# A change to a kernel

A Trainium2 kernel in raw Bass. Each change is traced through the code before it is run; then its result is given, and at the end why.

## The inputs

From the reference program:

~~~python
D_MODEL = 1024
BATCH = 1
SEQ = 256
DEPTH = 2
HEAD_DIM = 64
N_Q_A = 16
N_KV_A = 2
GROUP_A = N_Q_A // N_KV_A
WINDOW = 128
BLOCK = 128
N_H_B = 16
ROT_DIM = HEAD_DIM // 4
ROPE_THETA = 500000.0
D_FF = -(-8 * D_MODEL // (3 * 256)) * 256
N_MIXERS = 2
N_A = (DEPTH + 1) // 2
N_B = DEPTH // 2
QKV_A = (N_Q_A + 2 * N_KV_A) * HEAD_DIM
QKV_B = 3 * N_H_B * HEAD_DIM
EPS = 1e-6
DEPTH_2 = 1
D_MIX = D_MODEL
D_A = D_MIX // 2
D_B = D_MIX - D_A
N_HEADS_A = 8
HEAD_DIM_A = D_A // N_HEADS_A
N_GROUPS_B = 8
GROUP_DIM_B = D_B // N_GROUPS_B
CHUNK = 128
CONV_WIDTH = 31
D_IN = 2 * D_A + 2 * D_B
D_FF_2 = -(-8 * D_MODEL // (3 * 256)) * 256
N_MOD = 6
_drawn_inputs = setup_inputs
def setup_inputs(seed=0):
    out = dict(first_inputs(seed))
    for name, value in second_inputs(seed + 1).items():
        if name != "x":
            out[name + "_2"] = value
    return out
def setup_inputs(seed=0):
    import zlib
    import numpy as np
    out = dict(_drawn_inputs(seed))
    spreads = {}
    factors = {'ada_b': 3.793,
     'norm1_g': 4.121,
     'q_norm_a': 8.0,
     'k_norm_a': 8.0,
     'sinks_a': 6.178,
     'b_in_2': 6.057,
     'a_ln_g_2': 18.811,
     'a_ln_b_2': 43.473,
     'b_conv_b_2': 4.953,
     'b_gn_g_2': 7.866,
     'b_gn_b_2': 40.211,
     'out_norm_a_g_2': 3.547,
     'out_norm_b_g_2': 2.994,
     'a_spatial_b_2': 4.201,
     'norm2_g_2': 4.137,
     'ada_f_b_2': 2.717}
    for name, (base, spread) in spreads.items():
        noise = np.random.default_rng([zlib.crc32(name.encode()), seed]).standard_normal(out[name].shape)
        drawn = base * np.exp(spread * noise) if base else spread * noise
        out[name] = __import__('jax').numpy.asarray(drawn.astype(out[name].dtype))
    for name, factor in factors.items():
        out[name] = (out[name] * factor).astype(out[name].dtype)
    return out
~~~

## The kernel

This version passes the check below. Parts that the changes do not touch are left out, as marked.

~~~python
from contextlib import ExitStack
import numpy as np
import concourse.bass as bass
from concourse import mybir
F32 = mybir.dt.float32
F32R = mybir.dt.float32r
BF16 = mybir.dt.bfloat16
I32 = mybir.dt.int32
ALU = mybir.AluOpType
ACT = mybir.ActivationFunctionType
AX_X = mybir.AxisListType.X
P = 128
D = 1024
T = 256
KT = D // P
HD = 64
DFF = 2816
FT = DFF // P
FG = FT // 2
DA = 512
CONV = 31
PE_TAPS = 18
DIAGS = 8
EPS = 1e-6
THETA = 500000.0
ROT = HD // 4
SCALE = HD ** -0.5
NEG = -1e30
UNITS = [("qkv_a", 5), ("wo_a", 4), ("gu0", 22), ("dn0", 11), ("qkv_b", 12), ("wo_b", 4), ("gu1", 22),
         ("dn1", 11), ("w_in", 8), ("w_out", 4), ("gu2", 22), ("dn2", 11)]
BANKS = [("qkv_a", 2), ("wo_a", 2), ("gu0", 11), ("dn0", 3), ("qkv_b", 6), ("wo_b", 2), ("gu1", 11),
         ("dn1", 3), ("w_in", 4), ("w_out", 2), ("gu2", 11), ("dn2", 3)]
def starts(counts):
    at, out = 0, {}
    for name, n in counts:
# ... lines 36 to 42 stand in the diff
DN_BLOCKS = [17, 30, None]
QKV_B_BLOCKS = [21, 22, 23]
QKV_B_COLS = [0, 1024, 2048, 512, 1536, 2560]
MIX_BLOCK = 34
MODS_BY_NORM = [4, 10, 16, 22, 28, 34, 40]
MODS_BY_OUT = [6, 18, 30]
MODS_BY_DOWN = [12, 24, 36]
QA_GROUPS = [[0], [1, 2, 3, 4], [5, 6, 7, 8]]
QA_ROWS = [8, 0, 1, 2, 3, 4, 5, 6, 7]
QA_PRODUCT = [0, 4, 5, 6, 7, 0, 1, 2, 3]
ROWS = [("ada_b", 96), ("ada_b_2", 48), ("ada_f_b", 16), ("norm2_g", 16), ("norm1_g_2", 8),
        ("norm2_g_2", 8), ("norm_f_g", 8), ("b_in_2", 16), ("b_conv_b_2", 4), ("b_gn_g_2", 4),
        ("b_gn_b_2", 4), ("out_norm_a_g_2", 4), ("out_norm_b_g_2", 4), ("gap", 20),
        ("norm1_g", 16), ("q_norm_a", 1), ("k_norm_a", 1), ("b_conv_w_2", 4 * CONV)]
COL = starts(ROWS)
N_ROWS = sum(n for _, n in ROWS)
ROW_TILES = -(-N_ROWS // P)
ROWS_IN_TILE = [P, COL["gap"] - P, P, N_ROWS - 3 * P]
EARLY_ROWS, LATE_ROWS = (0, 2), (1, 3)
def row_pieces():
    out = []
    for name, n in ROWS:
        r = 0
        while r < n:
            at = COL[name] + r
            k = min(n - r, P - at % P)
            out.append((name, r, k, at // P, at % P))
            r += k
    return [piece for piece in out if piece[0] != "gap"]
def row_dmas(tiles):
    return sum(2 if name in ("q_norm_a", "k_norm_a") else 1 for name, _, _, tile, _ in row_pieces() if tile in tiles)
KEPT = [("ident", P), ("rot", P), ("blk", P), ("ones", P), ("tneg", P), ("oneg", P), ("cols", 8)]
TEMP = [("swap", P), ("mask_a", 3 * P), ("mask_b", P)]
K0 = starts(KEPT)
K_W = sum(n for _, n in KEPT)
T0 = starts(TEMP)
T_W = sum(n for _, n in TEMP)
C_INVF, C_ROPE, C_KEEP, C_EPS, C_HALFPI, C_ONE = range(6)
def constants():
    k = np.zeros((P, K_W), np.float32)
# ... lines 83 to 88 left out
    for base in (0, HD):
# ... lines 90 to 99 left out
    for base in (0, HD):
# ... lines 101 to 122 left out
def build(nc, a, out):
    ctx = ExitStack()
    with ctx:
# ... lines 126 to 151 left out
        with s1:
# ... lines 153 to 163 left out
            QA = sb("QA", [P, 9, T], F32, s1)
# ... lines 165 to 170 left out
            QN = sb("QN", [P, 4, T], F32, s1)
# ... lines 172 to 250 left out
        qb_ev, sb_z, sb_zp, sb_az, sb_ex, sb_ln, sb_sp, sb_e, sb_a, sb_o = (
            sem(n) for n in ("qb_ev", "sb_z", "sb_zp", "sb_az", "sb_ex", "sb_ln", "sb_sp", "sb_e", "sb_a", "sb_o"))
# ... lines 253 to 267 left out
        qkv_b_src, wo_b_src = kp(a["wqkv_b"][0]), kp(a["wo_b"][0])
# ... lines 269 to 294 left out
        def _(sp):
# ... lines 296 to 307 left out
            def ada_block(b):
                ada_load(ada_src[b // 12], 512 * (b % 12), b)
# ... lines 310 to 314 left out
            def load_square(base, k, src, col, half=None):
                unit_free(base, k)
                s, t0 = slot(base, k), 4 * (k % 2 if half is None else half)
                for q in range(2):
                    sp.dma_start(RAW[:, s, 1024 * q:1024 * q + 1024].rearrange("p (t n) -> p t n", t=2),
                                 src[:, t0 + 2 * q:t0 + 2 * q + 2, col:col + 512]).then_inc(landed[s], 16)
# ... lines 321 to 326 left out
            def load_down(layer, base, k, row, i=0):
                rows = [row, row + 1]
                unit_free(base, k, i)
                s = slot(base, k)
                for q in range(2):
                    sp.dma_start(RAW[:, s, 1024 * q:1024 * q + 1024].rearrange("p (t n) -> p t n", t=1),
                                 down_src[layer][:, bass.ds(rows[q], 1), :]).then_inc(landed[s], 16)
            def feed_forward(layer):
                base, (b0, steps) = U0[f"gu{layer}"], GU_BLOCKS[layer]
                def step(i, before, first):
                    b = b0 + before
                    for k in range(4):
                        load_gate_up(layer, base + 4 * before, k, i * 512 + (512 * before + 256 * (k // 2)), i)
                        if k % 2 == 1:
                            col = i * 512 + 512 * (first % 12 + b - first)
                            ada_load(ada_src[first // 12], col, b, i, (k // 2,))
                step(0, 0, b0)
                before = 0 if layer == 2 else 1
                with sp.Fori(1 - before, 5 - before) as i:
                    step(i, before, b0 + 1)
                for k in range(2):
                    load_gate_up(layer, base + 20, k, 5 * 512)
                base, b0 = U0[f"dn{layer}"], DN_BLOCKS[layer]
                for k in range(2):
                    load_down(layer, base, k, 2 * k)
                if 5 in steps:
                    ada_block(GU_BLOCKS[layer][0] + 5)
                with sp.Fori(0, 2) as i:
                    for k in range(2, 6):
                        load_down(layer, base, k, i * 8 + 2 * k, i)
                        if k % 2 == 1 and b0 is not None:
                            b = b0 + k // 4
                            ada_load(ada_src[b // 12], i * 1024 + 512 * (b % 12), b, i * 2)
                load_down(layer, base, 10, 20)
            for b in range(len(EARLY)):
                for h in range(2):
                    sp.dma_start(EARLY[b][:, 4 * h:4 * h + 4, :],
                                 ada_src[0][:, 4 * h:4 * h + 4, 512 * b:512 * b + 512]).then_inc(early_landed[b][h], 16)
                if b == 0:
                    sp.dma_start(XTOK, a["x"][0].rearrange("(m p) d -> p m d", p=P)).then_inc(x_in, 16)
            unit_free(U0["qkv_a"], 0)
            for q in range(2):
                sp.dma_start(RAW[:, 0, 1024 * q:1024 * q + 1024].rearrange("p (t n) -> p t n", t=4),
                             qkv_a_src[:, 4 * q:4 * q + 4, D:D + 256]).then_inc(landed[0], 16)
            for k in range(3):
                load_square(U0["qkv_a"], 1 + k, qkv_a_src, 512 * (k // 2), k % 2)
            ada_block(4)
            load_square(U0["qkv_a"], 4, qkv_a_src, 512, 1)
            for k in range(3):
                load_square(U0["wo_a"], k, wo_a_src, 512 * (k // 2))
            ada_block(5)
            load_square(U0["wo_a"], 3, wo_a_src, 512)
            for b in range(6, 11):
# ... lines 380 to 389 stand in the diff
            for g in range(4):
                if g == 3:
                    ada_block(MIX_BLOCK)
                for k in range(2):
                    load_square(U0["w_in"], 2 * g + k, in_src, IN_COLS[g])
            for k in range(4):
                load_square(U0["w_out"], k, out_src, 512 * (k % 2), 1 - k // 2)
            feed_forward(2)
            for m in range(2):
                sp.wait_ge(o_copied, 2 * m + 2)
                sp.dma_start(out[0, m * P:(m + 1) * P, :], OUT[:, m, :]).then_inc(o_stored, 16)
            sp.wait_ge(o_stored, 32)
        @block.gpsimd
        def _(pool):
            pool.wait_ge(x_in, 16)
            pool.dma_start(CTMP[:, :], a["temp"]).then_inc(misc_in, 16)
            for h in range(2):
                pool.dma_start(SINK[:, h, :], a["sinks_a"][0].partition_broadcast(P)).then_inc(misc_in, 16)
            load_rows(pool, LATE_ROWS, late_rows_in)
            pool.wait_ge(w_used, U0["w_in"])
            pool.dma_start(WSP[:, :, :], a["a_spatial_w_2"][0].rearrange("h t s -> t h s")).then_inc(mx_in, 16)
            pool.dma_start(TRIL[:, :], a["tril"]).then_inc(mx_in, 16)
            for e in range(2):
                pool.dma_start(BSB[HD * e:HD * e + HD, :, :],
                               a["a_spatial_b_2"][0].rearrange("(j e) t -> e j t", e=2)[e].partition_broadcast(HD)).then_inc(mx_in, 16)
            pool.dma_start(LNG[:, :], a["a_ln_g_2"][0].partition_broadcast(P)).then_inc(mx_in, 16)
            pool.dma_start(LNB[:, :], a["a_ln_b_2"][0].partition_broadcast(P)).then_inc(mx_in, 16)
            pool.dma_start(BV[:, :], a["b_in_2"][0, DA:2 * DA].partition_broadcast(P)).then_inc(mx_in, 16)
        @block.scalar
        def _(act):
            act.dma_start(CONST[:, :], a["kept"]).then_inc(const_in, 16)
            act.dma_start(POSI[:, :], a["positions"][0].partition_broadcast(P)).then_inc(pos_in, 16)
            def high(base, k, i=0):
                s = slot(base, k)
                act.wait_ge(landed[s], landed_by(base, k, i))
                if base + k >= 4:
                    act.wait_ge(w_used, base + k - 3 + 4 * i)
                act.activation(WH[:, s, :], RAW[:, s, :], ACT.Copy).then_inc(h_ready, 1)
            def wait_tile(stage, group, n, last_unit):
                if n < 2:
# ... lines 430 to 432 left out
            def norm(n, before=None):
# ... lines 434 to 439 left out
                if before is not None:
# ... lines 441 to 506 left out
            def qa_take(i):
# ... lines 508 to 517 left out
                rows = QA[:, 8, :] if i == 0 else QN[:, i % 4, :]
                gain = vc("k_norm_a" if i == 0 else "q_norm_a", 0)
                act.activation(rows, M[:, QA_PRODUCT[i], :], ACT.Copy, scale=gain).then_inc(qa_gain, 1)
# ... lines 521 to 581 left out
            base = U0["qkv_b"]
            def qb_copy(g):
                if g % 3 < 2:
                    dst, at = (QB, KB)[g % 3], 4 * (g // 3)
                    for n in range(4):
                        wait_tile("qkv_b", g, n, base + 2 * g + 1)
                        act.activation(dst[:, at + n, :], M[:, 4 * (g % 2) + n, :], ACT.Copy,
                                       scale=SCALE if g % 3 == 0 else 1.0).then_inc(qb_ev, 1)
                else:
                    for m in range(2):
                        if m == 0:
                            act.wait_ge(bank_done, BD["qkv_b"] + g + 1)
                        else:
                            act.wait_ge(w_used, base + 2 * g + 2)
                        at = 512 * (g // 3)
                        act.activation(VB[:, m, at:at + 512], MB[:, 2 * (g % 2) + m, :], ACT.Copy).then_inc(qb_ev, 1)
            def sb_softplus(h):
                act.wait_ge(sb_az, h + 1)
                act.activation(AZ[:, h % 3, :], AZ[:, h % 3, :], ACT.Exp).then_inc(sb_ex, 1)
                act.wait_ge(sb_ex, h + 1)
                act.activation(AZ[:, h % 3, :], AZ[:, h % 3, :], ACT.Ln, bias=cc(C_ONE)).then_inc(sb_ln, 1)
            def sb_weights(h):
                act.wait_ge(sb_e, h + 1)
                if h >= 2:
                    act.wait_ge(sb_o, h - 1)
                act.activation(AB[:, h % 2, :], AB4[:, 1 + h % 2, 0:384], ACT.Exp).then_inc(sb_a, 1)
            def sb_high(t):
                act.wait_ge(sb_o, 2 * t + 2)
                act.activation((OH if t < 4 else XH)[:, t, :], AUX[:, 0, :], ACT.Copy).then_inc(hh_ready, 1)
            high(base, 0)
            high(base, 1)
            norm(2)
            act.preload_act_table_set("natural_log_exp_and_others")
            high(base, 2)
            high(base, 3)
            high(base, 4)
            high(base, 5)
            qb_copy(0)
            high(base, 6)
            high(base, 7)
            qb_copy(1)
            high(base, 8)
            qb_copy(2)
            sb_softplus(0)
            sb_softplus(1)
            for h in range(16):
                if h % 2 == 0 and h >= 2:
                    sb_high((h - 2) // 2)
                sb_weights(h)
                if h == 2:
                    qb_copy(3)
                if h == 5:
# ... lines 634 to 643 stand in the diff
            high(base, 0)
            high(base, 1)
            norm(4)
            high(base, 2)
            high(base, 3)
            act.preload_act_table(ACT.Sigmoid)
            act.wait_ge(mx_wt_t, 1)
            for q in range(2):
                act.activation(WT[:, 4 * q:4 * q + 4, :], AB4[:, q, :].rearrange("p (h t) -> p h t", h=4), ACT.Copy).then_inc(mx_wt, 1)
            def diagonal(k, slot_, i=0):
                w = COL["b_conv_w_2"] + slot_ % 4
                act.activation(WSP[:, slot_, :], IDENT, ACT.Copy, scale=VC[:, bass.ds(k * 4 + w, 1)]).then_inc(dg_ready, 1)
            for q in range(DIAGS):
                diagonal(q // 4, q)
            high(base, 4)
            high(base, 5)
            for j in range(4):
                wait_tile("w_in", 0, j, base + 1)
                act.activation(SG[:, j, :], M[:, j, :], ACT.Sigmoid, bias=vc("b_in_2", 12 + j)).then_inc(mx_sg, 1)
            high(base, 6)
            high(base, 7)
            with act.Fori(1, PE_TAPS // 2) as i:
                for q in range(DIAGS):
                    act.wait_ge(dg_used, i * DIAGS + (q - DIAGS + 1))
                    diagonal(i * 2 + q // 4, q)
            act.preload_act_table(ACT.Sqrt)
            for j in range(4):
                act.wait_ge(gn_c, j + 1)
                act.activation(TMP[:, 4 + j, :], CV[:, j, :], ACT.Square).then_inc(gn_sq, 1)
            act.wait_ge(gn_var, 1)
            act.activation(GSTD[:, :], AUX[:, 5, 0:16], ACT.Sqrt, bias=cc(C_EPS)).then_inc(gn_std, 1)
            act.preload_act_table(ACT.Gelu)
            high(U0["w_out"], 0)
            for m in range(2):
                act.wait_ge(v_x, m + 1)
                act.activation(VN[:, m, :], VX[:, m, :], ACT.Gelu, accum_out=VST[:, m, 0:1]).then_inc(v_g, 1)
            high(U0["w_out"], 1)
            for m in range(2):
                act.wait_ge(v_c, m + 1)
                act.activation(VN[:, m, :], VX[:, m, :], ACT.Square, accum_out=VST[:, m, 2:3]).then_inc(v_s2, 1)
# ... lines 684 to 717 left out
        def _(dve):
            GAINS = [("norm1_g", 0), ("norm2_g", 0), ("norm1_g", 8), ("norm2_g", 8), ("norm1_g_2", 0),
                     ("norm2_g_2", 0), ("norm_f_g", 0)]
            def low(base, k, i=0):
                s = slot(base, k)
                dve.wait_ge(h_ready, base + k + 1 + 4 * i)
                dve.tensor_tensor(WL[:, s, :], RAW[:, s, :], WH[:, s, :], ALU.subtract).then_inc(l_ready, 1)
            def ada_sum(b, second, i=0, rows=range(KT)):
                for kt in rows:
                    w = EARLY[b if b < len(EARLY) else 0][:, kt, :]
                    scale = COND[:, KT * second + kt:KT * second + kt + 1]
                    if b < len(EARLY):
                        if kt % 4 == 0:
                            dve.wait_ge(early_landed[b][kt // 4], 16)
                    elif kt % 4 == 0:
                        dve.wait_ge(a_landed[kt // 4], 16 * (b + 1 - len(EARLY)) + 16 * i)
                    acc = ACC[:, acc_slot(b), :]
                    if kt == 0 and b >= len(EARLY):
                        dve.wait_ge(acc_red, b + i)
                    elif kt == 0 and b >= 2:
                        dve.wait_ge(acc_red, b - 1)
                    if kt == 0:
                        dve.tensor_scalar(acc, w, scale, None, ALU.mult).then_inc(a_chain, 1)
                    else:
                        dve.wait_ge(a_chain, 8 * b + kt + 8 * i)
                        dve.scalar_tensor_tensor(out=acc, in0=w, scalar=scale, in1=acc,
                                                 op0=ALU.mult, op1=ALU.add).then_inc(a_chain, 1)
            def ada_bias(b, i=0):
                dve.wait_ge(acc_red, b + 1 + i)
                at = bass.ds(i * 4 + 4 * b, 4)
                dve.tensor_tensor(MOD[:, at], ADP, VC[:, at], ALU.add).then_inc(mod_ready, 1)
# ... lines 749 to 781 left out
            def feed_forward(layer, before):
                base, m0 = U0[f"gu{layer}"], FT * layer
                b0, steps = GU_BLOCKS[layer]
# ... lines 785 to 801 left out
                norm(2 * layer + 1)
                low(base, 2)
                low(base, 3)
                ada_sum(b0, int(b0 >= 24))
                with dve.Fori(1, 5) as i:
                    low(base, 0, i)
                    low(base, 1, i)
                    products(i - 1, 0)
                    ada_bias(b0, i - 1)
                    ada_sum(b0, second, i, rows=range(0, 4))
                    product_lows(i - 1, 0)
                    low(base, 2, i)
                    products(i - 1, 1)
                    low(base, 3, i)
                    product_lows(i - 1, 1)
                    ada_sum(b0, second, i, rows=range(4, 8))
                low(base, 20)
                low(base, 21)
                products(4, 0)
                ada_bias(b0 + 4)
                product_lows(4, 0)
                base = U0[f"dn{layer}"]
                low(base, 0)
                products(4, 1)
                low(base, 1)
                product_lows(4, 1)
                if 5 in steps:
                    ada_sum(b0 + 5, second)
                products(5, 0)
                product_lows(5, 0)
                b0 = DN_BLOCKS[layer]
                with dve.Fori(0, 2) as i:
                    low(base, 2, i)
                    low(base, 3, i)
                    if b0 is not None:
                        ada_bias(b0 - 1, i * 2)
                        ada_sum(b0, layer, i * 2)
                    low(base, 4, i)
                    low(base, 5, i)
                    if b0 is not None:
                        ada_bias(b0, i * 2)
                        ada_sum(b0 + 1, layer, i * 2)
                low(base, 10)
                if b0 is not None:
                    ada_bias(b0 + 3)
            def add_down(layer):
                for j in range(KT):
                    if j < KT - 2:
                        dve.wait_ge(bank_done, BD[f"dn{layer}"] + j // 2 + 1)
                    else:
                        dve.wait_ge(w_used, U0[f"dn{layer}"] + 11)
                    add_tile(layer, 5, j, MODS_BY_DOWN[layer])
            def add_out(stage, layer, g):
                last = U0[stage] + (2 + g if stage == "wo_b" else 2 * g + 1)
                for n in range(4):
                    wait_tile(stage, g, n, last)
                    add_tile(layer, 2, 4 * g + n, MODS_BY_OUT[layer])
            dve.wait_ge(const_in, 16)
            dve.tensor_copy(IDB[:, :], IDENT).then_inc(masks_ready, 1)
            dve.wait_ge(pos_in, 16)
            A0, A1, A2, A3 = (ANG[:, q, :] for q in range(4))
            dve.tensor_copy(A3, POSI[:, :]).then_inc(ang_v, 1)
            dve.wait_ge(ang_v, 1)
            dve.tensor_scalar(A0, A3, cc(C_INVF), None, ALU.mult).then_inc(ang_v, 1)
            dve.wait_ge(ang_v, 2)
            dve.tensor_scalar(A1, A0, float(1 / (2 * np.pi)), ROUND, ALU.mult, ALU.add).then_inc(ang_v, 1)
            dve.wait_ge(ang_v, 3)
            dve.tensor_scalar(A2, A1, -ROUND, None, ALU.add).then_inc(ang_v, 1)
            for q, part in enumerate(two_pi_parts()):
                dve.wait_ge(ang_v, 4 + q)
                src, dst = (A0, A1) if q % 2 == 0 else (A1, A0)
                dve.scalar_tensor_tensor(out=dst, in0=A2, scalar=-part, in1=src, op0=ALU.mult, op1=ALU.add).then_inc(ang_v, 1)
            dve.wait_ge(ang_v, 8)
            dve.tensor_scalar(A0, A0, 3.1415925, -3.1415925, ALU.min, ALU.max).then_inc(ang_v, 1)
            dve.wait_ge(ang_v, 9)
            dve.scalar_tensor_tensor(out=A1, in0=A0, scalar=-1.0, in1=A0, op0=ALU.mult, op1=ALU.min).then_inc(ang_v, 1)
            dve.wait_ge(cond_ready, 1)
            ada_sum(0, 0)
            dve.wait_ge(vc_ready, len(EARLY_ROWS))
            for b in range(1, 4):
                ada_sum(b, 0)
                ada_bias(b - 1)
            low(U0["qkv_a"], 0)
            ada_bias(3)
            dve.wait_ge(ang_s, 2)
            dve.tensor_scalar(COS[:, :], COS[:, :], cc(C_ROPE), cc(C_KEEP), ALU.mult, ALU.add).then_inc(trig_ready, 1)
            dve.tensor_scalar(vc("q_norm_a", 0), vc("q_norm_a", 0), SCALE, None, ALU.mult).then_inc(gain_ready, 1)
            norm(0)
# ... lines 890 to 921 left out
            ada_sum(4, 0, rows=range(0, 4))
# ... lines 923 to 925 left out
            ada_sum(4, 0, rows=range(4, 8))
            low(base, 4)
            ada_bias(4)
            ada_sum(5, 0)
            qa_group(1)
            low(U0["wo_a"], 0)
            ada_bias(5)
# ... lines 933 to 978 left out
            for b in range(8):
                if b + 1 < 8:
                    sa_divide(b + 1)
                if b == 1:
                    qa_recip(2)
                if b + 2 < 8:
                    sa_max(b + 2)
                if b % 2 == 0 and b > 0:
                    ada_bias(5 + b // 2)
                half = KT // 2 * (b % 2)
                ada_sum(6 + b // 2, 0, rows=range(half, half + KT // 2))
                attn_low(1, b)
                if b in (1, 3, 5):
                    low(U0["wo_a"], (b + 1) // 2)
            ada_bias(9)
            ada_sum(10, 0)
            add_out("wo_a", 0, 0)
            def before_ffn_a():
                ada_bias(10)
                add_out("wo_a", 0, 1)
            feed_forward(0, before_ffn_a)
            base = U0["qkv_b"]
            def sb_abs(h):
                z = AB4[:, 1 + h % 2, 0:384]
                dve.wait_ge(sb_z, h + 1)
                if h >= 3:
                    dve.wait_ge(sb_sp, h - 2)
                dve.tensor_scalar(ZP[:, h % 3, :], z, 0.0, None, ALU.max).then_inc(sb_zp, 1)
                dve.wait_ge(sb_zp, h + 1)
                dve.scalar_tensor_tensor(out=AZ[:, h % 3, :], in0=ZP[:, h % 3, :], scalar=-2.0, in1=z,
                                         op0=ALU.mult, op1=ALU.add).then_inc(sb_az, 1)
            def sb_plus(h):
                dve.wait_ge(sb_ln, h + 1)
                if h >= 3:
                    dve.wait_ge(sb_e, h - 2)
                dve.tensor_tensor(SP[:, h % 3, :], ZP[:, h % 3, :], AZ[:, h % 3, :], ALU.add).then_inc(sb_sp, 1)
            low(base, 0)
            low(base, 1)
            add_down(0)
            norm(2)
            low(base, 2)
            low(base, 3)
# ... lines 1021 to 1044 stand in the diff
            base = U0["w_in"]
            low(base, 0)
            low(base, 1)
            add_down(1)
            norm(4)
            low(base, 2)
            low(base, 3)
            dve.wait_ge(mx_in, 112)
            dve.tensor_tensor(WSP[:, :, :], WSP[:, :, :], TRIL[:, :].unsqueeze(1).to_broadcast([P, 8, P]), ALU.mult).then_inc(mx_tril, 1)
            dve.memset(Y0[:, :, 0:CONV - 1], 0.0).then_inc(mx_pad, 1)
            low(base, 4)
            low(base, 5)
            for j in range(4):
                dve.wait_ge(mx_sg, j + 1)
                wait_tile("w_in", 1, j, base + 3)
                dve.scalar_tensor_tensor(out=Y0[:, j, CONV - 1:], in0=M[:, 4 + j, :], scalar=vc("b_in_2", 8 + j), in1=SG[:, j, :],
                                         op0=ALU.add, op1=ALU.mult).then_inc(mx_y0, 1)
            low(base, 6)
            low(base, 7)
            def tap(k, j):
                at = bass.ds(k, T) if not isinstance(k, int) else slice(k, k + T)
                w = COL["b_conv_w_2"] + j
                return Y0[:, j, at], VC[:, bass.ds(k * 4 + w, 1)]
            def taps(lo, hi):
                with dve.Fori(lo, hi) as k:
                    for j in range(4):
                        src, w = tap(k, j)
                        dve.wait_ge(cv_c, k * 4 + (j - 3 - 4 * PE_TAPS))
                        dve.scalar_tensor_tensor(out=CV[:, j, :], in0=src, scalar=w, in1=CV[:, j, :],
                                                 op0=ALU.mult, op1=ALU.add).then_inc(cv_c, 1)
            dve.wait_ge(mx_pad, 1)
            dve.wait_ge(mx_y0, 4)
            for j in range(4):
                src, w = tap(PE_TAPS, j)
                dve.tensor_scalar(CV[:, j, :], src, w, vc("b_conv_b_2", j), ALU.mult, ALU.add).then_inc(cv_c, 1)
            taps(PE_TAPS + 1, CONV)
            ada_sum(MIX_BLOCK, 1)
            for j in range(4):
                dve.wait_ge(dg_used, 4 * PE_TAPS - 2 + 2 * (j // 2))
                dve.wait_ge(cv_c, 4 * (CONV - PE_TAPS))
                dve.tensor_tensor(CV[:, j, :], CV[:, j, :], AUX[:, j, :], ALU.add).then_inc(cv_ready, 1)
            for j in range(4):
                dve.wait_ge(gn_mu, j // 2 + 1)
                dve.tensor_tensor(CV[:, j, :], CV[:, j, :], AUX[:, j, :], ALU.subtract).then_inc(gn_c, 1)
            low(U0["w_out"], 0)
            ada_bias(MIX_BLOCK)
            for m in range(2):
                if m == 0:
                    dve.wait_ge(bank_done, BD["w_in"] + 3)
                else:
# ... lines 1095 to 1118 left out
            def out_norm(turn, rows, name):
# ... lines 1120 to 1123 left out
                for j in range(4):
                    dve.scalar_tensor_tensor(out=TMP[:, 4 * q + j, :], in0=rows[:, j, :], scalar=vc(name, j), in1=ON_SPREAD[turn],
# ... lines 1126 to 1152 left out
        def _(pe):
# ... lines 1154 to 1157 left out
            def unit(base, k, i, taus, kts, x_of, first, last, by_rows=None, between=None):
# ... lines 1159 to 1162 left out
                if by_rows is not None:
                    pairs = [(q, n) for q in range(len(kts)) for n in range(len(taus))]
                for at, (q, n) in enumerate(pairs):
                    if by_rows is not None and n == 0:
# ... lines 1167 to 1177 left out
                    if between is not None and q == len(kts) - 1 and n < len(taus) - 1:
# ... lines 1179 to 1181 left out
            def group(base, g, st, i=0, fill=None, middle=None, between=None):
                taus = [(4 * st + n, n * P) for n in range(4)]
                unit(base, 2 * g, i, taus, range(0, 4), operand, True, False, fill)
                if fill is not None:
                    pe.wait_ge(xin_ready, KT * fill + KT)
                if middle is not None:
# ... lines 1188 to 1191 left out
            def values(base, k, kts, col, width, outs, first, last):
# ... lines 1193 to 1195 left out
                for m in range(2):
                    for q, kt in enumerate(kts):
                        rows = slice(m * P, m * P + P)
# ... lines 1199 to 1201 left out
                        pe.matmul(outs[m][0], XH[:, kt, rows], wh, start=start, stop=False, skip_group_check=True)
                        pe.matmul(outs[m][0], XL[:, kt, rows], wh, start=False, stop=False, skip_group_check=True)
                        mm = pe.matmul(outs[m][0], XH[:, kt, rows], wl, start=False, stop=ends, skip_group_check=True)
# ... lines 1205 to 1208 left out
            def ada_reduce(b, i=0):
                pe.wait_ge(a_chain, 8 * b + 8 + 8 * i)
                if b > 0:
                    pe.wait_ge(mod_ready, b + i)
                for j in range(4):
                    mm = pe.matmul(AUX[:, 6, j:j + 1], ACC[:, acc_slot(b), j * P:(j + 1) * P], cc(C_ONE), start=True, stop=True)
                mm.then_inc(acc_red, 1)
# ... lines 1216 to 1220 left out
            def norm(n, done=0, blocks=()):
                for j in range(done, KT):
                    mean_square(n, j)
                for b in blocks:
                    ada_reduce(b)
# ... lines 1226 to 1239 left out
            def feed_forward(layer):
                base, m0 = U0[f"gu{layer}"], FT * layer
                b0, steps = GU_BLOCKS[layer]
# ... lines 1243 to 1245 left out
                ada_reduce(b0)
                with pe.Fori(1, 5) as i:
                    for g in range(2):
                        pe.wait_ge(midf_ready, i * 4 + m0 + 2 * g - 2)
                        group(base, g, g, i, middle=(lambda: ada_reduce(b0, i)) if g == 1 else None)
# ... lines 1251 to 1255 left out
                def hidden_at(i, k):
                    def rows(kt):
                        at = bass.ds((i * 8 + kt) * T, T)
                        return MHF[:, at], MLF[:, at]
                    return rows
# ... lines 1261 to 1264 left out
                if 5 in steps:
                    ada_reduce(b0 + 5)
                pe.wait_ge(mid_ready, m0 + 22)
                b0 = DN_BLOCKS[layer]
                with pe.Fori(0, 2) as i:
                    for k in range(2, 6):
                        down_unit(base, k, hidden_at(i, k), range(8), None, False, False, i)
                        if k == 3 and b0 is not None:
                            ada_reduce(b0, i * 2)
                        if k == 5 and b0 is not None:
                            ada_reduce(b0 + 1, i * 2)
# ... lines 1276 to 1278 left out
            def down_unit(base, k, x_of, order, set0_free, first, ending, i=0, between=None, norm_at=None):
                s = slot(base, k)
                pe.wait_ge(l_ready, base + k + 1 + 4 * i)
                for at, n in enumerate(order):
                    if set0_free is not None and n == 0:
# ... lines 1284 to 1310 left out
            ada_reduce(0)
# ... lines 1312 to 1360 left out
            ada_reduce(4)
# ... lines 1362 to 1366 left out
            ada_reduce(5)
            unit(base, 4, 0, sets[1], range(4, 8), operand, False, True,
                 between=[lambda: qa_turn(2), lambda: qa_turn(3), lambda: qa_turn(4)])
            def sa_scores(b):
                for e in range(2):
                    rows = slice(HD * e, HD * e + HD)
                    keys = QA[rows, 8, :] if e == b // 4 else KS[rows, :]
                    bank = MB[:, 2 - 2 * (b % 2) + e, :]
                    pe.matmul(bank[:, 0:P], QA[rows, b, 0:P], keys[:, 0:P], start=True, stop=False, skip_group_check=True)
                    pe.matmul(bank[:, P:3 * P], QA[rows, b, P:2 * P], keys, start=False, stop=False, skip_group_check=True)
# ... lines 1377 to 1387 left out
            def sa_rows(b):
# ... lines 1389 to 1391 left out
                for e in range(2):
                    pe.wait_ge(sa_ptc, 2 * b + e + 1)
                    rows = slice(HD * e, HD * e + HD)
                    o = AUX[rows, 4, :]
# ... lines 1396 to 1407 left out
            for b in range(8):
# ... lines 1409 to 1411 left out
                if b % 2 == 0 and b > 0:
                    ada_reduce(5 + b // 2)
                sa_rows(b)
            ada_reduce(9)
            group(U0["wo_a"], 0, 0, 0, 1)
            group(U0["wo_a"], 1, 1, middle=lambda: ada_reduce(10), between=early_means(1))
            feed_forward(0)
            base = U0["qkv_b"]
            def sb_scores(h):
                t, rows = h // 2, slice(HD * (h % 2), HD * (h % 2) + HD)
# ... lines 1422 to 1424 left out
                pe.matmul(bank[:, 0:2 * P], KB[rows, t, 0:P], QB[rows, t, :], start=True, stop=False, skip_group_check=True)
                pe.matmul(bank[:, 2 * P:3 * P], KB[rows, t, P:2 * P], QB[rows, t, P:2 * P], start=False, stop=False, skip_group_check=True)
# ... lines 1427 to 1434 left out
            def sb_rows(h):
                t, e = h // 2, h % 2
                if t >= 1 and e == 0:
                    pe.wait_ge(xin_ready, KT * 4 + t)
                pe.wait_ge(sb_a, h + 1)
                o = AUX[HD * e:HD * e + HD, 0, :]
                v = slice(HD * h, HD * h + HD)
                pe.matmul(o, VB[:, 0, v], AB[:, h % 2, 0:2 * P], start=True, stop=False, skip_group_check=True)
                pe.matmul(o[:, P:2 * P], VB[:, 1, v], AB[:, h % 2, 2 * P:3 * P], start=False, stop=True, skip_group_check=True).then_inc(sb_o, 1)
# ... lines 1444 to 1459 left out
                s = slot(base, k)
                if q == 0:
                    pe.wait_ge(l_ready, base + k + 1)
                pe.wait_ge(xin_ready, KT * 4 + q + 1)
                xh, xl = heads(q)
                for n in range(4):
                    cols = slice(q * 512 + n * P, q * 512 + n * P + P)
                    mm = three(M[:, 4 * st + n, :], WH[:, s, cols], WL[:, s, cols], xh, xl,
                               first and q == 0 and n % 2 == 0, False)
                if q == 3:
                    mm.then_inc(w_used, 1)
            def value_rows(k, st, kts, m, half, first, last):
                s = slot(base, k)
                if m == 0 and half == 0:
                    pe.wait_ge(l_ready, base + k + 1)
                rows = slice(m * P, m * P + P)
                out_ = MB[:, 2 * st + m, :]
                for q in (2 * half, 2 * half + 1):
                    wh, wl = (w[:, s, 512 * q:512 * q + 512] for w in (WH, WL))
                    ends = last and q == 3
                    pe.matmul(out_, XH[:, kts[q], rows], wh, start=first and q == 0, stop=False, skip_group_check=True)
                    pe.matmul(out_, XL[:, kts[q], rows], wh, start=False, stop=False, skip_group_check=True)
                    mm = pe.matmul(out_, XH[:, kts[q], rows], wl, start=False, stop=ends, skip_group_check=True)
                if half == 1 and m == 1:
                    mm.then_inc(w_used, 1)
                elif half == 1 and last:
                    mm.then_inc(bank_done, 1)
            def project(c):
                k, at = 6 + c // 4, c % 4
                lower, kts = k % 2 == 0, range(4 * (k % 2), 4 * (k % 2) + 4)
                if c == 0:
                    pe.wait_ge(qb_ev, 8)
                if c == 8:
                    pe.wait_ge(qb_ev, 10)
                if c == 16:
                    pe.wait_ge(qb_ev, 14)
                if k < 10:
                    tiles_of(k, 1 if k < 8 else 0, kts, at, lower, not lower)
                else:
                    value_rows(k, 1, kts, at // 2, at % 2, lower, not lower)
# ... lines 1500 to 1521 stand in the diff
                        c += 1
                elif h == 8:
                    pe.wait_ge(qb_ev, 18)
                    rows_of(12, 0, 0, True)
                else:
                    if h == 12:
                        pe.wait_ge(qb_ev, 20)
                    rows_of(12 + (h - 8) // 4, (h - 8) // 4, (h - 8) % 4, True)
                if h + 2 < 16:
                    if h == 6:
                        pe.wait_ge(qb_ev, 18)
                    sb_scores(h + 2)
                if h == 0:
                    pe.wait_ge(qb_ev, 10)
                if h == 8:
                    pe.wait_ge(qb_ev, 20)
                sb_rows(h)
                if h < 8:
                    project(c)
                    c += 1
            assert c == 24
            last_rows = [[(4 * st + n, n * P) for n in range(4)] for st in range(2)]
            unit(U0["wo_b"], 2, 0, last_rows[0], range(4, 8), heads, False, True, by_rows=4)
            unit(U0["wo_b"], 3, 0, last_rows[1], range(4, 8), heads, False, True, between=early_means(3))
            feed_forward(1)
            base = U0["w_in"]
            norm(4, 4)
            group(base, 0, 0, 0, 6)
            pe.wait_ge(mx_tril, 1)
            for h in range(8):
                mm = pe.transpose(AB4[:, h // 4, (h % 4) * P:(h % 4) * P + P], WSP[:, h, :], IDENT)
            mm.then_inc(mx_wt_t, 1)
            group(base, 1, 1)
            pe.wait_ge(mx_wt, 2)
            pe.wait_ge(mx_pad, 1)
            pe.wait_ge(mx_y0, 4)
            def two_taps(i, k0, first, last):
                for q in range(DIAGS):
                    j, k = q % 4, q // 4
                    pe.wait_ge(dg_ready, i * DIAGS + (4 * k0 + q + 1))
                    rows = Y0[:, j, bass.ds(i * 2 + (k0 + k), T)] if not isinstance(i, int) else Y0[:, j, k0 + k:k0 + k + T]
                    pe.matmul(AUX[:, j, :], WSP[:, q, :], rows, start=first and k == 0 and j % 2 == 0, stop=last and k == 1,
                              skip_group_check=True).then_inc(dg_used, 1)
            two_taps(0, 0, True, False)
            with pe.Fori(1, PE_TAPS // 2 - 1) as i:
                two_taps(i, 0, False, False)
            two_taps(0, PE_TAPS - 2, False, True)
            pe.wait_ge(mx_sg, 4)
            outs = [(MB[:, m, :], True) for m in range(2)]
            values(base, 4, range(0, 4), 0, 512, outs, True, False)
            for j in range(4):
                pe.wait_ge(cv_ready, 2 + 2 * (j // 2))
                mm = pe.matmul(AUX[:, j, :], BLK, CV[:, j, :], start=True, stop=True, skip_group_check=True)
                if j % 2 == 1:
                    mm.then_inc(gn_mu, 1)
            ada_reduce(MIX_BLOCK)
            values(base, 5, range(4, 8), 0, 512, outs, False, True)
            for j in range(4):
                pe.wait_ge(gn_sq, j + 1)
                mm = token_means(AUX[:, 5, 4 * j:4 * j + 4], TMP[:, 4 + j, :], BLK[:, 0:P:HD], j == 0, True)
            mm.then_inc(gn_var, 1)
            taus = [(4 + n, n * P) for n in range(4)]
            unit(base, 6, 0, taus, range(0, 4), operand, True, False)
            pe.wait_ge(gn_rs, 1)
# ... lines 1586 to 1653 left out
~~~

## The check

Each version is built for the chip and then run in the instruction-level simulator with its race detector on. The run must end, and the outputs must be finite and agree with the reference within bounds. A version can fail by a data race, a semaphore race, a deadlock, NaN or inf, wrong values, a read of memory that it has not written, or a refusal by the build. The simulator fills memory that was never written with NaN and refuses most reads of bytes that still belong to an earlier tile.

## Change 1, to the kernel above

~~~diff
--- before.py
+++ after.py
@@ -36,7 +36,7 @@
         out[name] = at
         at += n
     return out
-STICK_UNITS = [[9], [10], [11], [], [12], [13], [], [14], [], [], [15], [], [], [], [], []]
+STICK_UNITS = [[9], [10], [11], [], [12], [], [13], [], [14], [], [15], [], [], [], [], []]
 U0 = starts(UNITS)
 BD = starts(BANKS)
 GU_BLOCKS = [(11, range(6)), (24, range(6)), (35, range(5))]
@@ -380,10 +380,10 @@
                 ada_block(b)
             feed_forward(0)
             for g in range(6):
+                for k in range(2):
+                    load_square(U0["qkv_b"], 2 * g + k, qkv_b_src, QKV_B_COLS[g])
                 if g in (1, 2, 3):
                     ada_block(QKV_B_BLOCKS[g - 1])
-                for k in range(2):
-                    load_square(U0["qkv_b"], 2 * g + k, qkv_b_src, QKV_B_COLS[g])
             for k in range(4):
                 load_square(U0["wo_b"], k, wo_b_src, 512 * (k % 2), k // 2)
             feed_forward(1)
@@ -634,10 +634,10 @@
                     qb_copy(4)
                 if h == 7:
                     qb_copy(5)
+                for u in STICK_UNITS[h]:
+                    high(base, u)
                 if h + 2 < 16:
                     sb_softplus(h + 2)
-                for u in STICK_UNITS[h]:
-                    high(base, u)
             sb_high(7)
             feed_forward(1)
             base = U0["w_in"]
@@ -1021,24 +1021,24 @@
             ada_sum(21, 0)
             low(base, 4)
             low(base, 5)
-            ada_bias(21)
-            ada_sum(22, 0)
             low(base, 6)
             low(base, 7)
-            ada_bias(22)
-            ada_sum(23, 0)
+            ada_bias(21)
+            sb_abs(0)
             low(base, 8)
-            sb_abs(0)
-            ada_bias(23)
             sb_abs(1)
             for h in range(16):
                 sb_plus(h)
                 if h % 2 == 0 and h >= 2:
                     attn_low(4, (h - 2) // 2)
+                for u in STICK_UNITS[h - 1] if h else ():
+                    low(base, u)
+                if h in (5, 9):
+                    ada_bias(22 + h // 8)
+                if h < 8:
+                    ada_sum(22 + h // 4, 0, rows=range(2 * (h % 4), 2 * (h % 4) + 2))
                 if h + 2 < 16:
                     sb_abs(h + 2)
-                for u in STICK_UNITS[h]:
-                    low(base, u)
             attn_low(4, 7)
             add_out("wo_b", 1, 0)
             feed_forward(1, lambda: add_out("wo_b", 1, 1))
@@ -1500,22 +1500,22 @@
             norm(2, 4)
             group(base, 0, 0, 0, 3)
             group(base, 1, 1)
-            ada_reduce(21)
             pe.wait_ge(qb_ev, 4)
             outs = [(MB[:, m, :], True) for m in range(2)]
             values(base, 4, range(0, 4), 0, 512, outs, True, False)
             pe.wait_ge(qb_ev, 8)
             sb_scores(0)
             values(base, 5, range(4, 8), 0, 512, outs, False, True)
-            ada_reduce(22)
+            ada_reduce(21)
             sb_scores(1)
             project(0)
             project(1)
-            ada_reduce(23)
             project(2)
             c = 3
             for h in range(16):
                 sb_logs(h)
+                if h in (4, 8):
+                    ada_reduce(21 + h // 4)
                 if h < 8:
                     for _ in range(2 if h < 5 else 1):
                         project(c)
~~~

### Trace

1. The hunks in order.
 - `STICK_UNITS`: unit 13 moves from turn 5 to 6, unit 14 from turn 7 to 8. Units 9 to 12 and 15 keep their turns.
 - SP (sync queue): for each g the two `load_square` calls now precede `ada_block`. Touches RAW slots, `landed`, the ada weight buffer, `a_landed`.
 - ACT: inside the h loop, `high` of the listed units moves ahead of `sb_softplus(h + 2)`. Touches WH, `h_ready`.
 - DVE: `ada_sum(22)` and `ada_sum(23)` leave the prologue and are spread over turns h = 0..7, two rows each. `ada_bias(22)` and `ada_bias(23)` move to h = 5 and 9. `low` of the stick units runs one turn later. Touches ACC, MOD, WL, `a_chain`, `mod_ready`, `l_ready`.
 - PE: `ada_reduce(21)` moves behind `values(base, 5, ...)`; 22 and 23 move to h = 4 and h = 8. Touches `AUX[:, 6, j:j + 1]`, `acc_red`.

2. New SP order, written out. `QKV_B_BLOCKS = [21, 22, 23]`. g=0: units 0, 1. g=1: units 2, 3, then ada 21. g=2: units 4, 5, then ada 22. g=3: units 6, 7, then ada 23. g=4: units 8, 9. g=5: units 10, 11. Before the change the order was 0, 1, ada 21, 2, 3, ada 22, 4, 5, ada 23, 6, 7, 8. In both orders unit 8 comes after ada 23.

3. New DVE order: `low` 2, 3, `ada_sum(21, 0)`, `low` 4, 5, 6, 7, `ada_bias(21)`, `sb_abs(0)`, `low(base, 8)`, `sb_abs(1)`, then the loop. In the loop `ada_sum(22 + h // 4, 0, rows=range(2 * (h % 4), ...))` gives rows 0,1 of block 22 at h=0, rows 2,3 at h=1, 4,5 at h=2, 6,7 at h=3, and block 23 at h=4..7. So no row of block 22 is consumed before `low(base, 8)` has issued on DVE.

4. Which buffer does an ada block land in? `w = EARLY[b if b < len(EARLY) else 0][:, kt, :]`: every later block is read from the one buffer `EARLY[0]`. Its halves are counted by `a_landed[kt // 4]` at `16 * (b + 1 - len(EARLY))`. So the DMA of block 23 overwrites the bytes of block 22, half by half. The body of `ada_load` is left out, so its wait is not printed. For correctness the first half of 23 cannot be written before rows 0..3 of 22 have been read, and those reads are reported by `a_chain`, incremented by each `ada_sum` row. If the wait counts rows of the half, the needed value is 8·22 + 4 = 180, reached at h = 1; the second half needs 184, at h = 3.

5. Can SP run past `ada_block(23)` and load unit 8 anyway? SP is one instruction stream, and the Trainium skill's DMA page says that a semaphore wait happens on the issuing sequencer before dispatch, not in the DMA engines. A wait inside `ada_block(23)` therefore holds back unit 8 behind it.

6. Does `low(base, 8)` really need unit 8's load? DVE: `dve.wait_ge(h_ready, base + k + 1 + 4 * i)`, that is base + 9. ACT raises it in `high(base, 8)`, whose first instruction is `act.wait_ge(landed[s], landed_by(base, k, i))`. `landed[s]` is raised for unit 8 only by SP's two DMAs in `load_square` (16 each). ACT issues `high` in order, so no other unit's `high` can supply count base + 9. The need is real.

7. The cycle. SP at `ada_block(23)` waits for rows of block 22 on DVE. DVE issues those rows only in loop turns 0..3, after `low(base, 8)`. `low(base, 8)` waits for `high(base, 8)`, which waits for unit 8's DMA, which SP issues after `ada_block(23)`. Four arrows closed: SP, DVE, ACT, SP.

8. Did the old order have the same shape? There ada 23 preceded units 6, 7, and DVE ran `ada_sum(22, 0)` after `low(base, 5)` and before `low(base, 6)`. Units 4, 5 were issued by SP before ada 23, so `ada_sum(22)` could run and free the buffer. It closes. The change kept ada 23 ahead of unit 8 but moved its release behind unit 8's `low`. Moving ada 23 later by two units covers `low` 6 and 7 only; one more unit is missing.

9. Are ada 21 and ada 22 sound? Ada 21 is issued after units 2, 3 and `ada_sum(21)` follows `low` 3. Ada 22 needs `ada_sum(21)` consumed; that stands before `low` 4, and units 4, 5 are already issued. Both pass, so execution does get as far as ada 23.

10. Does PE stall earlier? `values(base, 4, ...)` and 5 need `low` 4, 5, which exist. `qb_ev` 8 comes from `qb_copy(0)` and `qb_copy(1)`, the latter after `high(base, 7)`. `high(base, 7)` needs `w_used` base + 4, given by the two groups. `ada_reduce(21)` then needs `a_chain` 8·21 + 8 = 176, reached by `ada_sum(21)`. `ada_bias(21)` waits for `acc_red` 22, which that reduction gives. `sb_abs(0)` waits for `sb_z` 1; the increment is in omitted lines of `sb_scores`, and `sb_scores(0)` is issued before `values(base, 5)`. DVE reaches `low(base, 8)`.

11. Remaining places. PE `ada_reduce(22)` at h = 4 needs `a_chain` 184, complete after DVE turn 3; `ada_bias(22)` at h = 5 follows it. `ada_reduce(23)` at h = 8 needs 192 and `mod_ready` 23 from DVE turn 5; `ada_bias(23)` is at h = 9. These pair up. Unit 12 has `high` at h = 4 and `low` at h = 5, before `rows_of(12, ...)` at h = 8. Unit 13 has `high` at 6 and `low` at 7, before its rows at h = 12. `high` of unit 14 at h = 8 waits for `w_used` of unit 10, whose last turn is c = 19: c starts at 3, reaches 18 after h = 4 and 20 after h = 5. It closes. Units 9 to 11 sit on `STICK_UNITS[h - 1]`, so unit 11 is lowered at h = 3, before `project(20)` at h = 6. No second fault shows there.

12. Weighing. The only hidden link is the wait in `ada_load`. With any wait that protects `EARLY[0]` the cycle holds on every schedule; with none, an unprotected overwrite would already have raced in the passing version, which checks with the race detector. The forecast is a hang: SP at `ada_block(23)`, ACT at `high(base, 8)`, DVE at `low(base, 8)`, and PE running out of work behind them.

Verdict before the run: it deadlocks (chance of passing: 4 in 100).

### Result

The version deadlocked.

~~~text
DeadlockException: Deadlock detected!
simulate(): machine quiescent with 44 timeline(s) still parked — deadlock:
  core 0 I-1497: parked on SemWait { wait: SyncWait { sync_type: semaphore, id: 102, ant_name: Some("landed2"), wait_mode: sem_ge_imm, wait_value: Some(416), wait_reg: None }, receive_overhead_ns: 4 }
  core 0 I-3430: parked on SemWait { wait: SyncWait { sync_type: semaphore, id: 104, ant_name: Some("h_ready"), wait_mode: sem_ge_imm, wait_value: Some(51), wait_reg: None }, receive_overhead_ns: 7 }
  core 0 I-376: parked on SemWait { wait: SyncWait { sync_type: semaphore, id: 118, ant_name: Some("a_chain"), wait_mode: sem_ge_imm, wait_value: Some(180), wait_reg: None }, receive_overhead_ns: 0 }
  core 0 I-6852: parked on SemWait { wait: SyncWait { sync_type: semaphore, id: 188, ant_name: Some("sb_sp"), wait_mode: sem_ge_imm, wait_value: Some(1), wait_reg: None }, receive_overhead_ns: 29 }
[cut]
~~~

## Trying a fix

Step 7 found this cycle: SP's ada 23 likely waits for `a_chain` 180, ACT's `high(base, 8)` for `landed2` 416, DVE's `low(base, 8)` for `h_ready` 51. `low` 10 and 11 also precede count 184, so ada 23 must follow unit 11, not merely unit 8.

~~~diff
--- before.py
+++ after.py
@@ -383,6 +383,6 @@
                 for k in range(2):
                     load_square(U0["qkv_b"], 2 * g + k, qkv_b_src, QKV_B_COLS[g])
-                if g in (1, 2, 3):
-                    ada_block(QKV_B_BLOCKS[g - 1])
+                if g in (1, 2, 5):
+                    ada_block(QKV_B_BLOCKS[min(g, 3) - 1])
             for k in range(4):
                 load_square(U0["wo_b"], k, wo_b_src, 512 * (k % 2), k // 2)
~~~

SP now issues units 8 to 11 before ada 23. DVE can lower them through turn 3 and reach counts 180 and 184; ada 23 then lands for turn 4, and unit 12, needed in turn 5, follows it. Block order and increments stay the same. The remaining risk is a race or a second cycle in the left-out waits of the moved reductions and copies, which the first hang would have hidden. Chance of passing: 80 in 100.

The patched version passed the check.

The run confirms that the cycle is gone and that no second fault hid behind it; the patched version was not run on a chip. The patch cures the fault and keeps the spread sums. It gives up block 23's place ahead of units 8 to 11. "ada 23 must follow unit 11" holds for the block issued whole: its first half needs only 180, reached before `low` 10. The wait in `ada_load` was guessed.

## Why change 1 failed

A refill of a single buffer may stand in a load queue only behind the loads needed before that buffer is consumed; the rule comes from the code and the message. Before the change, `ada_sum(22, 0)` stood ahead of `low(base, 6)`, and units 4 and 5 were already issued. The Trainium skill's hang page names unsatisfiable semaphore waits as a cause, so a chip would hang too (not run).

The trace in hindsight. The forecast was right, by the true cause; steps 4 to 7 decided it.

These statements are false. Step 1 says that `low` of the stick units runs one turn later; for units 13 and 14 it runs two turns later (5 to 7 and 7 to 9), because their `STICK_UNITS` turn moved as well. Step 7: "Four arrows closed: SP, DVE, ACT, SP" has three arrows, SP on DVE, DVE on ACT, ACT on SP. Step 8: "one more unit is missing" is too few. `low` 9 in turn 1 precedes count 180, and `low` 10 and 11 precede 184, so units 8 to 11 are missing ahead of a block 23 issued whole. The patched version places it there. Other recounted numbers hold: 180 at h = 1, 184 at h = 3, c = 18 after h = 4 and 20 after h = 5, `acc_red` 22.

Steps 4 and 5 rested on the left-out wait in `ada_load`; the parked count in the message bears them out. Step 10 used the left-out `sb_z` increment. No second fault was named, and the run showed none.

To carry over. When consumption of a reused buffer is moved later on one engine, list the loads that the loading queue holds behind that buffer's next refill, and check that none is needed before the consumption.
